# A change to a kernel

A Trainium2 kernel in raw Bass. Each change is traced through the code before it is run; then its result is given, and at the end why.

## The inputs

From the reference program:

~~~python
D_MODEL = 1024
BATCH = 1
SEQ = 1024
DEPTH = 1
CHUNK = 64
D_MLSTM = D_MODEL // 2
D_POOL = D_MODEL - D_MLSTM
N_HEADS = 4
HEAD_DIM = D_MLSTM // N_HEADS
CONV_WIDTH = 4
POOL_WINDOWS = (2, 4, 8, 16)
N_POOL_GROUPS = len(POOL_WINDOWS)
POOL_GROUP_DIM = D_POOL // N_POOL_GROUPS
N_EXPERT_GROUPS = 4
EXPERTS_PER_GROUP = 8
N_EXPERTS = N_EXPERT_GROUPS * EXPERTS_PER_GROUP
TOP_K = 2
D_EXPERT = D_MODEL // 2
MOE_BLOCK = 128
EPS = 1e-6
COL_U = 0
COL_V = COL_U + D_MLSTM
COL_O = COL_V + D_MLSTM
COL_I = COL_O + D_MLSTM
COL_F = COL_I + N_HEADS
COL_P = COL_F + N_HEADS
IN_COLS = COL_P + D_POOL
N_MIXERS = 3
N_HEADS_2 = 16
HEAD_DIM_2 = D_MODEL // N_HEADS_2
Q_BLOCK = 128
SG_CHUNK = 128
SG_WIDTH = D_MODEL
SG_GROUPS = 8
SG_GROUP_DIM = SG_WIDTH // SG_GROUPS
CONV_WIDTH_2 = 31
D_FF = 4 * D_MODEL
N_A = (DEPTH + 2) // N_MIXERS
N_B = (DEPTH + 1) // N_MIXERS
N_C = DEPTH // N_MIXERS
_drawn_inputs = setup_inputs
def setup_inputs(seed=0):
    out = dict(first_inputs(seed))
    for name, value in second_inputs(seed + 1).items():
        if name != "x":
            out[name + "_2"] = value
    return out
def setup_inputs(seed=0):
    import zlib
    import numpy as np
    out = dict(_drawn_inputs(seed))
    spreads = {}
    factors = {'b_igate': 200.0,
     'mlstm_norm_g': 3.845,
     'b_pool': 3.77,
     'b_router_group': 4.393,
     'b_router_expert': 4.141,
     'final_g': 2.733,
     'norm_mix_2': 7.982,
     'fox_q_norm_2': 8.0,
     'fox_k_norm_2': 8.0,
     'norm_mlp_2': 8.0}
    for name, (base, spread) in spreads.items():
        noise = np.random.default_rng([zlib.crc32(name.encode()), seed]).standard_normal(out[name].shape)
        drawn = base * np.exp(spread * noise) if base else spread * noise
        out[name] = jnp.asarray(drawn.astype(out[name].dtype))
    for name, factor in factors.items():
        out[name] = (out[name] * factor).astype(out[name].dtype)
    return out
~~~

## The kernel

This version passes the check below. Parts that the changes do not touch are left out, as marked.

~~~python
from contextlib import ExitStack
import concourse.bass as bass
from concourse import mybir
F32 = mybir.dt.float32
F32R = mybir.dt.float32r
I32 = mybir.dt.int32
U32 = mybir.dt.uint32
BF16 = mybir.dt.bfloat16
ALU = mybir.AluOpType
ACT = mybir.ActivationFunctionType
X = mybir.AxisListType.X
P = 128
S = 1024
D = 1024
TT = S // P
KT = D // P
HALF = 512
# ... lines 18 to 31 left out
MAXB = S * 2 // P + NE
HF = 16
DH = 64
PAIRS = HF // 2
FF = 4096
FB = FF // HALF
LATE = 6 * D + 2 * P
def build(nc, a, out):
    top = ExitStack()
    with top:
        def sbuf(ctx, name, shape, dt=F32):
            return ctx.enter_context(nc.sbuf_tensor(name, shape, dt))
        sems = []
        def phase(f, *more, free=True):
            def sem(name):
                sems.append(nc.alloc_semaphore(name))
                return sems[-1]
            f(nc, a, sbuf, sem, psum, bank, ident, ones, mhalf, mods, *more)
            if free:
                nc.clear_and_free_semaphores(sems)
                nc.all_engine_barrier()
                sems.clear()
        psum = top.enter_context(nc.psum_tensor("psum", [P, 8, HALF], F32))
        bank = [psum[:, i, :] for i in range(8)]
        ident = sbuf(top, "ident", [P, P])
        ones = sbuf(top, "ones", [P, P])
        mhalf = sbuf(top, "minus_half", [P, 1])
        mods = nc.dram_tensor("modulation_rows", [12, D], F32, kind="Internal").ap()
        normed_dram = nc.dram_tensor("normed_rows", [S, D], F32, kind="Internal").ap()
        moe_dram = nc.dram_tensor("expert_rows", [MAXB * P, D], F32, kind="Internal").ap()
        f_dram = nc.dram_tensor("log_forget_sums", [HF, S], F32, kind="Internal").ap()
        heads_dram = nc.dram_tensor("heads_outputs", [D, S], F32, kind="Internal").ap()
        rows_dram = (nc.dram_tensor("decay_rows", [TT, HM * P], F32, kind="Internal").ap(),
                     nc.dram_tensor("inter_rows", [TT, HM * P], F32, kind="Internal").ap(),
# ... lines 66 to 71 stand in the diff
            phase(mixer, x1_dram, normed_dram, moe_dram, rows_dram, chosen)
            late = sbuf(xs, "late_rows", [P, LATE])
            rows_i = sbuf(xs, "slot_rows", [P, 2, TT], I32)
            gate2 = sbuf(xs, "token_gates", [P, TT, 2])
            w_qkv = sbuf(xs, "w_qkv", [P, KT // 2, 3 * P])
# ... lines 77 to 88 stand in the diff
    DM = HM * P
    decay_dram, inter_dram, aprev_dram = rows_dram
    gl8, gm8, em8, oh, mem, io = chosen
    with ExitStack() as ctx:
# ... lines 93 to 99 left out
        hTh = sbuf(ctx, "mix_hT_high", [P, KT, S], F32R)
        hTl = sbuf(ctx, "mix_hT_low", [P, KT, S], F32R)
# ... lines 102 to 136 left out
        wl = [sem("x_w0"), sem("x_w1")]
        s_hi, s_lo, mm, ev, cv, pc, z, s_vt, s_vc, s_sl = [sem("x_" + n) for n in
# ... lines 139 to 145 left out
        s_ma, s_ms, s_me, s_mw = [sem("m_" + n) for n in ("acc", "sums", "row", "stored")]
# ... lines 147 to 155 left out
        r_z, r_abs, r_ln, r_ch, r_exp, r_st, r_tr, r_pk = [sem("g_" + n) for n in
            ("mask", "abs", "log", "chain", "exp", "stored", "turned", "columns")]
# ... lines 158 to 165 left out
        woh, wol = hTh, hTl
# ... lines 167 to 174 left out
        xt, xn = acc, bt
# ... lines 176 to 186 left out
        n_x1, n_sq, n_e, n_rs, n_sc, n_xn, n_tr, n_ht, n_lg, n_lc, n_gain, n_ch = [sem("norm_" + n) for n in
# ... lines 188 to 190 left out
        NT = len(tiles)
        first = {kind: [t[0] for t in tiles].index(kind) for kind in "ugpvo"}
        groups = [(0, 0), (1, 0), (0, 1), (1, 1)] + [(n, hf) for n in range(2, NT) for hf in range(2)]
# ... lines 194 to 196 left out
        quota = [8, 4, 4, 4, 4] + [7] * (NT - 5)
        until = [min(NP, sum(quota[:n + 1])) for n in range(NT)]
# ... lines 199 to 209 left out
        with nc.Block() as block:
            @block.sync
            def _(sp):
# ... lines 213 to 221 left out
                def weights(n):
                    kind, m, at = tiles[n]
                    if n >= 2:
                        sp.wait_ge(s_lo, n - 1)
                    if kind == "g":
                        for g in range(2):
                            sp.dma_start(wb[:, n % 2, :, 32 * g:32 * g + HM], w_in_pk[:, :, at + HM * g:at + HM * (g + 1)]).then_inc(wl[n % 2], 16)
                    else:
                        sp.dma_start(wb[:, n % 2], w_in_pk[:, :, at:at + P]).then_inc(wl[n % 2], 16)
# ... lines 231 to 242 left out
                def out_weights(n):
                    k = wo_ks[n]
                    sp.dma_start(wo_raw[n], a["w_out"][0, k * P:(k + 1) * P, :]).then_inc(d_wo[n], 16)
# ... lines 246 to 299 left out
                sp.wait_ge(s_lo, NT - 1)
                sp.dma_start(grow, mods[GATE_A:GATE_A + 1, :].to_broadcast([P, D])).then_inc(d_gate, 16)
# ... lines 302 to 306 left out
                sp.dma_start(shift2, mods[SHIFT_F:SHIFT_F + 1, :].to_broadcast([P, D])).then_inc(d_rows, 16)
                sp.wait_ge(s_lo, NT)
# ... lines 309 to 314 left out
                sp.dma_start(scale2, mods[SCALE_F:SCALE_F + 1, :].to_broadcast([P, D])).then_inc(d_rows, 16)
# ... lines 316 to 319 left out
                for i in range(1, TT + 2):
                    if i >= 2:
                        sp.wait_ge(n_x1, i - 1)
                        sp.dma_start(x1_dram[(i - 2) * P:(i - 1) * P, :], xt[:, i % 2, :]).then_inc(d_x1[i % 2], 16)
                    if 1 <= i < TT - 1:
                        rows(i + 1)
                    if i >= 2:
                        sp.wait_ge(n_xn, i - 1)
                        sp.dma_start(normed_dram[(i - 2) * P:(i - 1) * P, :], xn[:, i % 2, :]).then_inc(d_xn[i % 2], 16)
# ... lines 329 to 335 left out
            def _(pool):
                pool.memset(bt[:], 0.0).then_inc(z, 1)
                pool.memset(zrow[:], 0.0).then_inc(z, 1)
                pool.memset(ones[:], 1.0).then_inc(idm, 1)
                pool.memset(ident[:], 0.0).then_inc(idm, 1)
                pool.memset(mhalf[:], -0.5).then_inc(idm, 1)
# ... lines 342 to 348 left out
                for t in range(TT):
# ... lines 350 to 352 left out
                    pool.tensor_tensor(stat[:, t, 1:2], stat[:, t, 0:1], mhalf[:], ALU.pow).then_inc(s_rs, 1)
# ... lines 354 to 364 left out
                for g in range(HM):
# ... lines 366 to 376 left out
                    pool.tensor_tensor(pp[:, g, :], src, pp[:, g, :], ALU.subtract).then_inc(p_sum, 1)
# ... lines 378 to 1056 left out
def moe(nc, a, sbuf, sem, psum, bank, ident, ones, mhalf, mods, x1_dram, normed_dram, moe_dram, late, rows_i, gate2, w_qkv, idb, cm, chosen):
    gl8, gm8, em8, oh, mem, io = chosen
    with ExitStack() as ctx:
# ... lines 1060 to 1062 left out
        WE = KT * DE
# ... lines 1064 to 1070 left out
        with ExitStack() as c2:
            wh = sbuf(c2, "w_high", [P, 2, WE], F32R)
            wl = sbuf(c2, "w_low", [P, 2, WE], F32R)
            xg = sbuf(c2, "gathered", [P, 2, D])
            hTh = sbuf(c2, "block_hT_high", [P, KT, P], F32R)
            hTl = sbuf(c2, "block_hT_low", [P, KT, P], F32R)
# ... lines 1077 to 1155 left out
            with nc.Block() as block:
                @block.sync
                def _(sp):
# ... lines 1159 to 1169 left out
                    for n, row in enumerate((mods[GATE_F:GATE_F + 1, :], a["final_g"].rearrange("(o n) -> o n", o=1), a["norm_mix_2"],
                                             mods[6 + SHIFT_A:7 + SHIFT_A, :], mods[6 + SCALE_A:7 + SCALE_A, :])):
                        sp.dma_start(late[:, n * D:(n + 1) * D], row.to_broadcast([P, D])).then_inc(t_gr, 16)
# ... lines 1173 to 1196 left out
                    for g in range(3):
                        sp.dma_start(w_qkv[:, :, g * P:(g + 1) * P], w_pk[:, 0:4, g * D:g * D + P]).then_inc(t_wq, 16)
                    sp.wait_ge(t_fg, 2)
                    for t in range(2):
                        sp.dma_start(late[:, (4 + t) * D:(5 + t) * D], x1_dram[t * P:(t + 1) * P, :]).then_inc(t_x1, 16)
# ... lines 1202 to 1204 left out
                def _(pool):
# ... lines 1206 to 1237 left out
                    def evacuate(n, u, left):
# ... lines 1239 to 1241 left out
                        if left >= 2:
# ... lines 1243 to 1245 left out
                            pool.dma_start(moe_dram[bass.ds(n * P, P), :], ob[:, u, :]).then_inc(s_out[u], 16)
# ... lines 1247 to 1249 left out
                    for u in range(2):
                        pool.dma_start(moe_dram[u * P:u * P + 1, :], x1_dram[0:1, :]).then_inc(s_out[u], 16)
                    pool.wait_ge(t_gr, 80)
                    pool.tensor_tensor(late[:, 4 * D:5 * D], late[:, 4 * D:5 * D], late[:, 2 * D:3 * D], ALU.mult).then_inc(t_fg, 1)
                    cf = late[:, 6 * D:6 * D + P]
                    pool.memset(cf, 0.0).then_inc(t_cz, 1)
                    pool.tensor_copy(idb[:], ident[:]).then_inc(t_cz, 1)
# ... lines 1257 to 1260 left out
                    pool.tensor_copy(cm[:], cf).then_inc(t_cz, 1)
                    pool.wait_ge(t_fg, 1)
                    pool.tensor_tensor(late[:, 2 * D:3 * D], late[:, 2 * D:3 * D], late[:, 4 * D:5 * D], ALU.add).then_inc(t_fg, 1)
# ... lines 1264 to 1270 left out
                def _(pe):
# ... lines 1272 to 1298 left out
                    pe.transpose(bank[2][0:1, 0:P], bcol[:], ident[:]).then_inc(t_bt, 1)
# ... lines 1300 to 1342 left out
                def _(act):
                    def high_h(m):
# ... lines 1345 to 1347 left out
                        act.activation(hTh[:].rearrange("p k t -> p (k t)"), turned, ACT.Copy).then_inc(s_hh, 1)
# ... lines 1349 to 1359 left out
                    def step(n, u, left):
# ... lines 1361 to 1363 left out
                        act.activation(gTh[:], bank[4].rearrange("p (j t) -> p j t", t=P), ACT.Copy).then_inc(s_gh, 1)
# ... lines 1365 to 1376 left out
                        if left >= 1:
                            act.wait_ge(s_us, down_at(n, left) * 2 + 2)
                            act.wait_ge(s_out[u], n * 8 + (16 - 8 * u))
                            act.activation(ob[:, u, 0:HALF], bank[5], ACT.Copy)
                            act.activation(ob[:, u, HALF:D], bank[6], ACT.Copy).then_inc(s_ob, 1)
                        if left == 0:
                            act.wait_ge(s_om, n)
                            act.sem_inc(s_own2, 1)
                            act.dma_start(moe_dram[bass.ds(n * P - P, P), :], ob[:, 1 - u, :]).then_inc(s_last, 16)
                            act.wait_ge(s_ob, n + 2)
                            act.sem_inc(s_own2, 1)
                            act.dma_start(moe_dram[bass.ds(n * P, P), :], ob[:, u, :]).then_inc(s_last, 16)
# ... lines 1389 to 1391 left out
                def _(dve):
                    def low_h(m):
                        dve.wait_ge(s_hh, m + 1)
                        dve.tensor_tensor(hTl[:].rearrange("p k t -> p (k t)"), turned,
                                          hTh[:].rearrange("p k t -> p (k t)").bitcast(F32), ALU.subtract).then_inc(s_hl, 1)
# ... lines 1397 to 1405 left out
                    dve.tensor_tensor(gex[:], gl8[:, :, 0:EG], over(gm8[:, :, 0], EG), ALU.subtract).then_inc(t_go, 1)
                    dve.tensor_tensor(ed[:], em8[:, :, 1], em8[:, :, 0], ALU.subtract).then_inc(t_go, 1)
# ... lines 1408 to 1412 left out
                    link(dve.tensor_scalar(nb[:], rest[:], WHOLE, float(P), ALU.subtract, ALU.mult))
# ... lines 1414 to 1417 left out
                    link(dve.tensor_tensor(starts[:], ends[:], nb[:], ALU.subtract))
# ... lines 1419 to 1426 left out
                    link(dve.tensor_scalar(blk[:], blk[:], WHOLE, float(P), ALU.subtract, ALU.mult))
                    dve.tensor_tensor(pos[:], row[:], blk[:], ALU.subtract).then_inc(t_row, 1)
# ... lines 1429 to 1438 left out
                    dve.tensor_copy(rows_i[:], row[:]).then_inc(t_ch, 1)
# ... lines 1440 to 1446 left out
                    link(dve.reciprocal(gate2[:, :, 0], er[:]))
                    link(dve.tensor_tensor(gate2[:, :, 1], gate2[:, :, 0], ed[:], ALU.mult))
# ... lines 1449 to 1454 left out
                    def step(n, u, left):
# ... lines 1456 to 1460 left out
                        dve.tensor_tensor(gTl[:], bank[4].rearrange("p (j t) -> p j t", t=P), gTh[:].bitcast(F32), ALU.subtract).then_inc(s_gl, 1)
# ... lines 1462 to 1469 left out
                        if left == 0:
# ... lines 1471 to 1473 left out
                            dve.tensor_tensor(ob[:, u, :], psum[:, 5:7, :].rearrange("p b n -> p (b n)"), grow, ALU.mult).then_inc(s_ob, 1)
                    over_blocks(dve, step)
def split_mm(pe, out, stationary, moving, start, stop):
    (sh, sl), (mh, ml) = stationary, moving
# ... lines 1478 to 1485 stand in the diff
        with ExitStack() as c2:
            W3 = 3 * P
            QUADS = TT // 2
            NG = PAIRS * 2 * QUADS
            NT = PAIRS * TT
            NB = NT // 2
            wh = sbuf(c2, "w_qkv_high", [P, KT, W3 + HF], F32R)
            wl = sbuf(c2, "w_qkv_low", [P, KT, W3 + HF], F32R)
# ... lines 1494 to 1506 left out
            F = late[:, 0:2 * S].rearrange("p (h s) -> p h s", h=2)
            pe_ = late[:, 2 * S:2 * S + 11 * P]
            po_ = late[:, 2 * S + 11 * P:2 * S + 26 * P]
            o = late[:, 2 * S + 26 * P:3 * S + 26 * P]
# ... lines 1511 to 1513 left out
            with ExitStack() as early:
                r0 = sbuf(early, "result0", [P, 2, D])
                r1 = sbuf(early, "result1", [P, 2, D])
                zr = sbuf(early, "final_rows", [P, 2, D])
                x3rd = sbuf(early, "third_rows", [P, D])
                junk = sbuf(early, "squares", [P, D])
# ... lines 1520 to 1525 left out
            final, fgain, fshift = [late[:, n * D:(n + 1) * D] for n in range(1, 4)]
            xr = (late[:, 4 * D:5 * D], late[:, 5 * D:6 * D], x3rd[:])
# ... lines 1528 to 1533 left out
            s_wf, s_wfh, s_wfl, s_lz, s_ft, s_fx, s_fa, s_fe, s_fl, s_fm, s_fs, s_fst = [sem("v_" + n) for n in
                ("wforget", "high", "low", "logits", "turned", "rows", "abs", "exp", "ln", "log_forget", "sums", "stored")]
            s_la = sem("v_last")
            turned = [psum[:, b:b + 2, :].rearrange("p b (k t) -> p (b k) t", t=P) for b in (0, 2)]
            s_gain, s_gn, s_c = sem("a_gain"), sem("a_gain_scaled"), sem("a_consts")
            s_w, s_wh, s_wl = sem("a_w_loaded"), sem("a_w_high"), sem("a_w_low")
            s_pj, s_raw, s_vh, s_vl = sem("a_projected"), sem("a_qk_rows"), sem("a_v_high"), sem("a_v_low")
# ... lines 1541 to 1547 stand in the diff
            def number(n, blocks):
                for b in range(blocks if 0 <= n < NG else 0):
                    y_block[n, b] = len(y_block)
                    z_block[n, b] = len(z_block) + len(z_batch)
            def number_batch(m):
# ... lines 1553 to 1572 left out
            with nc.Block() as block:
                @block.sync
                def _(sp):
# ... lines 1576 to 1581 left out
                    def forget(i, h):
                        if i >= 1:
                            sp.wait_ge(s_add, 16 * (i - 1) + 8 * h + 8)
                        sp.dma_start(F[:, h, :], f_dram[2 * i + h:2 * i + h + 1, :].to_broadcast([P, S])).then_inc(s_f[h], 16)
                    def residual(t):
                        if t >= 3:
                            sp.wait_ge(s_tr, t - 2)
                        sp.dma_start(xr[t % 3], x1_dram[t * P:(t + 1) * P, :]).then_inc(s_x1[t % 3], 16)
                    def forget_half(c):
                        at = slice(c * HALF, (c + 1) * HALF)
                        sp.wait_ge(s_fs, c + 1)
                        sp.dma_start(f_dram[:, at], fr[:, 1, :]).then_inc(s_fst, 16)
# ... lines 1594 to 1596 left out
                        for h in range(2):
                            sp.dma_start(F[:, h, at], f_dram[h:h + 1, at].to_broadcast([P, HALF])).then_inc(s_f[h], 16)
                    def store(t):
                        sp.wait_ge(s_xo, t + 1)
                        sp.dma_start(x2_dram[t * P:(t + 1) * P, :], zr[:, t % 2, :]).then_inc(s_xs[t % 2], 16)
# ... lines 1602 to 1628 left out
                    for i in range(PAIRS):
                        if i + 1 < PAIRS:
                            forget(i + 1, 0)
                            forget(i + 1, 1)
# ... lines 1633 to 1641 stand in the diff
                        if t >= 2:
                            pool.wait_ge(s_x2, t - 1)
                        for k, r in enumerate((r0, r1)):
                            pool.indirect_dma_start(r[:, t % 2, :], None, moe_dram,
                                                    bass.IndirectOffsetOnAxis(ap=rows_i[:, k, t:t + 1], axis=0)).then_inc(s_g[k][t % 2], 16)
                    def rstd(t):
# ... lines 1648 to 1653 left out
                        pool.tensor_tensor(stat[:, t, 2:4], stat[:, t, 0:2], mhalf[:].to_broadcast([P, 2]), ALU.pow).then_inc(s_rt, 1)
                    def root(m):
# ... lines 1656 to 1660 left out
                        pool.tensor_tensor(ss[:, m % 2, :], ss[:, m % 2, :], mhalf[:].to_broadcast([P, 8]), ALU.pow).then_inc(s_rq, 1)
                    def clear_even():
                        pool.memset(kl[0][:].bitcast(F32), 0.0).then_inc(s_c, 1)
                    def clear_odd():
                        for u in range(2):
                            pool.wait_ge(s_xs[u], 16 * (TT // 2))
                        pool.memset(kl[1][:].bitcast(F32), 0.0).then_inc(s_kz, 1)
                    gather(0)
                    gather(1)
# ... lines 1670 to 1681 stand in the diff
                    root(0)
                    rstd(5)
                    rstd(6)
                    rstd(7)
# ... lines 1686 to 1698 left out
                def _(pe):
                    def turn_rows(t):
# ... lines 1701 to 1703 left out
                        for k in range(KT):
                            ins = pe.transpose(turned[t % 2][:, k, :], xr[t % 3][:, k:D:KT], ident[:])
                        ins.then_inc(s_tr, 1)
                    def turn_forget(c):
# ... lines 1708 to 1710 left out
                        for t in range(4):
                            ins = pe.transpose(bank[7][0:HF, t * P:(t + 1) * P], lz[:, 4 * c + t, :], ident[:])
                        ins.then_inc(s_ft, 1)
                    def project(q, ks):
                        if not 0 <= q < NT:
# ... lines 1716 to 1722 left out
                        for k in ks:
# ... lines 1724 to 1728 left out
                            ins = split_mm(pe, bank[4][:, 0:cols], (hTh[:, k, at], hTl[:, k, at]), (wh[:, k, 0:cols], wl[:, k, 0:cols]), k == 0, k == KT - 1)
                            if k % 4 == 3:
                                ins.then_inc(s_pj, 1)
                    def logits(n, u):
# ... lines 1733 to 1739 left out
                        if u == 0:
                            pe.wait_ge(s_hi, z_batch[4 * i + g] + 1)
                            pe.wait_ge(s_lo, z_batch[4 * i + g] + 1)
# ... lines 1743 to 1750 left out
                        pe.matmul(bank[b + c // HALF][:, m - P:m], idb[:], cm[:], start=False, stop=True).then_inc(s_lg, 1)
                    def turn_probs(n, b):
# ... lines 1753 to 1756 left out
                        if z >= 2:
                            pe.wait_ge(s_hi, z - 1)
                            pe.wait_ge(s_lo, z - 1)
                        if b == 0:
                            pe.wait_ge(s_p, 2 * n + 2)
                        for s in (2 * b, 2 * b + 1):
                            for u in range(2):
# ... lines 1764 to 1766 left out
                                ins = pe.transpose(bank[5 + z % 2][:, at:at + P], probs(n, u)[:, s * P:(s + 1) * P], ident[:])
                        ins.then_inc(s_t, 1)
                    def weigh(n, b):
# ... lines 1770 to 1774 left out
                        if b == 0 and n >= 1:
                            pe.wait_ge(s_o, n)
                        if b == 0 and n == 0:
                            pe.wait_ge(s_fx, 2)
                        pe.wait_ge(s_lo, z_block[n, b] + 1)
# ... lines 1780 to 1788 left out
                    def turn_batch(m):
# ... lines 1790 to 1792 left out
                        if z >= 2:
                            pe.wait_ge(s_hi, z - 1)
                            pe.wait_ge(s_lo, z - 1)
# ... lines 1796 to 1960 left out
                def _(act):
                    def high_weights(m):
# ... lines 1963 to 1965 left out
                        if i >= 1:
                            act.wait_ge(s_pj, 2 * (TT * i - 1) + c + 1)
                        act.activation(wh[:, 4 * c:4 * c + 4, 0:W3], w[:], ACT.Copy).then_inc(s_wh, 1)
# ... lines 1969 to 1975 left out
                    def high_probs(n, b):
# ... lines 1977 to 1985 left out
                        act.activation(pTh[:, y % 2, 0:width], bank[5 + z % 2][:, 0:width], ACT.Copy).then_inc(s_hi, 1)
                    def copy_out(n):
# ... lines 1988 to 1991 left out
                        if g == 0 and h == 0 and i >= 1:
                            act.wait_ge(s_st, 16 * i)
# ... lines 1994 to 2233 left out
                def _(dve):
# ... lines 2235 to 2319 left out
                    def first_result(t):
# ... lines 2321 to 2323 left out
                        dve.scalar_tensor_tensor(xr[t % 3], r0[:, t % 2, :], gate2[:, t, 0:1], xr[t % 3], ALU.mult, ALU.add).then_inc(s_mg, 1)
                    def second_result(t):
                        dve.wait_ge(s_g[1][t % 2], 16 * (t // 2) + 16)
                        dve.wait_ge(s_mg, t + 1)
                        dve.scalar_tensor_tensor(xr[t % 3], r1[:, t % 2, :], gate2[:, t, 1:2], xr[t % 3], ALU.mult, ALU.add).then_inc(s_x2, 1)
# ... lines 2329 to 2333 left out
                    def low_rows(t):
                        dve.wait_ge(s_hh, t + 1)
                        dve.tensor_tensor(hTl[:, :, t * P:(t + 1) * P], turned[t % 2], hTh[:, :, t * P:(t + 1) * P].bitcast(F32), ALU.subtract).then_inc(s_hl, 1)
# ... lines 2337 to 2353 left out
                    def forget_min(c):
                        dve.wait_ge(s_fl, c + 1)
                        dve.scalar_tensor_tensor(fr[:, 0, :], fr[:, 0, :], 0.0, fr[:, 1, :], ALU.min, ALU.subtract).then_inc(s_fm, 1)
# ... lines 2357 to 2584 left out
                    for n in range(3 * QUADS, NG + QUADS, QUADS):
                        fresh = n % TT == 0 and 0 <= n and n // TT + 1 < PAIRS
# ... lines 2587 to 2630 left out
                        add_out(n + 1)
                        low_probs(n + 2, 1)
                        inverted(n + 3, 0)
                        v_low(n + 10)
                        inverted(n + 3, 1)
# ... lines 2636 to 2642 stand in the diff
    o_d = o_dram.rearrange("(k p) n -> p k n", p=P)
    w_d = a["fox_w_out_2"][0].rearrange("(k p) n -> p k n", p=P)
# ... lines 2645 to 2655 stand in the diff
            shift = sbuf(early, "n_shift", [P, D])
# ... lines 2657 to 2663 stand in the diff
        w2l = sbuf(c2, "w_mlp_out_low", [P, 2, D], F32R)
        gTh = sbuf(c2, "hiddenT_high", [P, 2, S], F32R)
# ... lines 2666 to 2673 stand in the diff
        n_gain, n_sq, n_e, n_rs, n_sc, n_sh, n_tr, n_hi, n_lo = [sem("n_" + n) for n in
            ("gain", "square", "eps", "rstd", "scaled", "shifted", "turned", "high", "low")]
        l1, l2, s_gr = sem("h_w1"), sem("h_w2"), sem("h_gate_row")
        s_own, s_out = sem("h_carrier"), sem("h_stored")
        s_w1h, s_w1l, s_w2s, s_w2h, s_w2l = [sem("h_" + n) for n in ("w1_high", "w1_low", "w2_scaled", "w2_high", "w2_low")]
        s_h, s_rl, s_sq, s_gh, s_gl, s_o, s_r = [sem("h_" + n) for n in ("hidden", "relu", "squared", "g_high", "g_low", "out", "residual")]
        groups = [(0, 0), (1, 0), (0, 1), (1, 1)]
        def turned(t):
            return psum[:, 4 + 2 * (t % 2):6 + 2 * (t % 2), :].rearrange("p b (k t) -> p (b k) t", t=P)
        def over_blocks(eng, body):
            with eng.Fori(0, NB // 2 - 1) as i:
                for u in range(2):
                    body(i * 2 + u, u, False)
            for u in range(2):
                body(NB - 2 + u, u, u == 1)
# ... lines 2689 to 2699 stand in the diff
                        sp.dma_start(sq[:], mods[6 + SCALE_F:7 + SCALE_F, :].to_broadcast([P, D])).then_inc(s_row, 16)
                        sp.dma_start(shift[:], mods[6 + SHIFT_F:7 + SHIFT_F, :].to_broadcast([P, D])).then_inc(s_row, 16)
                sp.dma_start(x3[:], x2_dram.rearrange("(t p) n -> p t n", p=P)).then_inc(s_x, 16)
                sp.wait_ge(s_lo, 2 * KT)
                sp.dma_start(w1[:], w1_d[:, :, 0:W]).then_inc(l1, 16)
                sp.wait_ge(s_m, NO)
                sp.dma_start(w2[:], w2_d[:, 0:2, :]).then_inc(l2, 16)
                sp.dma_start(frow[:], mods[6 + GATE_F:7 + GATE_F, :].to_broadcast([P, D])).then_inc(s_gr, 16)
                def load(n, u, last):
# ... lines 2709 to 2712 left out
                    sp.dma_start(w1[:], w1_d[:, :, bass.ds(n * W + W, W)]).then_inc(l1, 16)
# ... lines 2714 to 2717 left out
                for t in range(TT):
                    sp.wait_ge(s_r, (NB - 1) * NO + 2 * t + 2 + 4)
                    sp.dma_start(out[0, t * P:(t + 1) * P, :], x3[:, t, :]).then_inc(s_out, 16)
                sp.wait_ge(s_out, 16 * TT)
            @block.gpsimd
            def _(pool):
                for t in range(TT):
# ... lines 2725 to 2727 left out
                    pool.tensor_tensor(stat[:, t, 1:2], stat[:, t, 0:1], mhalf[:], ALU.pow).then_inc(n_rs, 1)
            @block.tensor
            def _(pe):
                pe.sem_inc(s_h, 1)
                pe.sem_inc(s_o, 1)
                def mixed(j, b, k):
                    t, hf = divmod(j, 2)
                    rows, at = slice(t * P, (t + 1) * P), slice(hf * HALF, (hf + 1) * HALF)
                    return split_mm(pe, bank[b], (hTh[:, k, rows], hTl[:, k, rows]), (wh[:, k, at], wl[:, k, at]), k == 0, k == KT - 1)
                def turn_rows(t):
# ... lines 2738 to 2740 left out
                    for k in range(KT):
                        ins = pe.transpose(turned(t)[:, k, :], xn[:, t % 2, k:D:KT], ident[:])
                    ins.then_inc(n_tr, 1)
                for k in range(KT):
                    pe.wait_ge(s_lo, 2 * k + 2)
# ... lines 2746 to 2765 left out
                def products(n, u, last):
                    first = isinstance(n, int) and n == 0
                    pe.wait_ge(s_w1l, n + 2)
                    for g, (m, hf) in enumerate(groups):
# ... lines 2770 to 2775 left out
                        for k in range(KT):
                            ins = split_mm(pe, bank[g], (w1h[:, u, k, m * P:(m + 1) * P], w1l[:, u, k, m * P:(m + 1) * P]),
                                           (hTh[:, k, at], hTl[:, k, at]), k == 0, k == KT - 1)
# ... lines 2779 to 2782 left out
                    for j in range(NO):
# ... lines 2784 to 2792 left out
                        ins.then_inc(s_o, 1)
# ... lines 2794 to 2801 left out
            def _(act):
                act.sem_inc(s_rl, 4)
                def square(t):
# ... lines 2805 to 2807 left out
                    act.activation(sq[:], x3[:, t, :], ACT.Square, accum_out=stat[:, t, 0:1]).then_inc(n_sq, 1)
                def high_rows(t):
                    act.wait_ge(n_tr, t + 1)
                    act.wait_ge(s_m, 2 * t + 2)
                    act.activation(hTh[:, :, t * P:(t + 1) * P], turned(t), ACT.Copy).then_inc(n_hi, 1)
                def high1(n, u):
                    act.wait_ge(l1, n * 16 + 16)
                    act.activation(w1h[:, u], w1[:], ACT.Copy).then_inc(s_w1h, 1)
                def step(n, u, last):
                    act.wait_ge(s_w2s, n + 1)
                    act.wait_ge(s_o, n * NO + 1)
                    act.activation(w2h[:], w2[:], ACT.Copy).then_inc(s_w2h, 1)
                    for g in range(5):
# ... lines 2821 to 2823 left out
                            act.activation(rl[:, g % 2, :], bank[g], ACT.Relu).then_inc(s_rl, 1)
                        if g >= 1:
                            m, hf = groups[g - 1]
                            act.wait_ge(s_sq, n * 4 + g + 2)
                            act.activation(gTh[:, m, hf * HALF:(hf + 1) * HALF], gf[:, (g - 1) % 2, :], ACT.Copy).then_inc(s_gh, 1)
# ... lines 2829 to 2838 stand in the diff
                square(2)
                square(3)
                high_rows(0)
                high_rows(1)
                square(4)
# ... lines 2844 to 2856 left out
            def _(dve):
# ... lines 2858 to 2862 left out
                def add_mix(t):
                    for hf in range(2):
# ... lines 2865 to 2871 left out
                        dve.tensor_tensor(x3[:, t, at], x3[:, t, at], mix[:, j % 2, :], ALU.add).then_inc(s_res, 1)
                def scaled_rows(t):
# ... lines 2874 to 2876 left out
                    dve.scalar_tensor_tensor(xn[:, t % 2, :], x3[:, t, :], stat[:, t, 1:2], gain[:], ALU.mult, ALU.mult).then_inc(n_sc, 1)
                    dve.wait_ge(n_sc, t + 1)
                    dve.tensor_tensor(xn[:, t % 2, :], xn[:, t % 2, :], shift[:], ALU.add).then_inc(n_sh, 1)
                def low_rows(t):
                    dve.wait_ge(n_hi, t + 1)
                    dve.tensor_tensor(hTl[:, :, t * P:(t + 1) * P], turned(t), hTh[:, :, t * P:(t + 1) * P].bitcast(F32), ALU.subtract).then_inc(n_lo, 1)
                def low1(n, u):
                    dve.wait_ge(s_w1h, n + 1)
                    dve.tensor_tensor(w1l[:, u], w1[:], w1h[:, u].bitcast(F32), ALU.subtract).then_inc(s_w1l, 1)
                def step(n, u, last):
                    dve.wait_ge(l2, n * 16 + 16)
                    dve.tensor_tensor(w2[:], w2[:], frow[:].unsqueeze(1).to_broadcast([P, 2, D]), ALU.mult).then_inc(s_w2s, 1)
                    dve.wait_ge(s_w2h, n + 1)
                    dve.tensor_tensor(w2l[:], w2[:], w2h[:].bitcast(F32), ALU.subtract).then_inc(s_w2l, 1)
                    for g in range(5):
# ... lines 2892 to 2895 left out
                        if g >= 1:
                            m, hf = groups[g - 1]
                            dve.wait_ge(s_gh, n * 4 + g)
                            dve.tensor_tensor(gTl[:, m, hf * HALF:(hf + 1) * HALF], gf[:, (g - 1) % 2, :],
                                              gTh[:, m, hf * HALF:(hf + 1) * HALF].bitcast(F32), ALU.subtract).then_inc(s_gl, 1)
                    for j in range(NO):
                        t, hf = divmod(j, 2)
                        at = slice(hf * HALF, (hf + 1) * HALF)
                        if j == NO // 2 and not last:
                            low1(n + 1, 1 - u)
                        dve.wait_ge(s_o, n * NO + j + 2)
# ... lines 2907 to 2915 stand in the diff
                dve.wait_ge(s_x, 16)
                add_mix(0)
                add_mix(1)
                add_mix(2)
                add_mix(3)
# ... lines 2921 to 2958 left out
~~~

## The check

Each version is built for the chip and then run in the instruction-level simulator with its race detector on. The run must end, and the outputs must be finite and agree with the reference within bounds. A version can fail by a data race, a semaphore race, a deadlock, NaN or inf, wrong values, a read of memory that it has not written, or a refusal by the build. The simulator fills memory that was never written with NaN and refuses most reads of bytes that still belong to an earlier tile.

## Change 1, to the kernel above

~~~diff
--- before.py
+++ after.py
@@ -66,6 +66,7 @@
                      nc.dram_tensor("state_decays", [1, TT * HM], F32, kind="Internal").ap())
         x1_dram = nc.dram_tensor("first_residual", [S, D], F32, kind="Internal").ap()
         x2_dram = nc.dram_tensor("second_residual", [S, D], F32, kind="Internal").ap()
+        stored = nc.alloc_semaphore("heads_stored")
         with ExitStack() as xs:
             chosen = (sbuf(xs, "group_logits", [P, TT, 8]), sbuf(xs, "group_max", [P, TT, 8]), sbuf(xs, "expert_max", [P, TT, 8]),
                       sbuf(xs, "expert_onehot", [P, 2, TT, NE], BF16), sbuf(xs, "membership", [P, TT, NE], BF16), sbuf(xs, "iota_32", [P, NE]))
@@ -77,12 +78,19 @@
             idb = sbuf(xs, "ident_bf16", [P, P], BF16)
             cm = sbuf(xs, "causal_bf16", [P, P], BF16)
             phase(moe, x1_dram, normed_dram, moe_dram, late, rows_i, gate2, w_qkv, idb, cm, chosen)
-            phase(attention, x1_dram, moe_dram, x2_dram, f_dram, heads_dram, late, rows_i, gate2, w_qkv, idb, cm, free=False)
+            with ExitStack() as ahead:
+                sbuf(ahead, "ahead_offset", [P, D // 2])
+                w_ahead = sbuf(ahead, "fox_w_out_ahead", [P, 2, D])
+                o_ahead = sbuf(ahead, "fox_out_o_ahead", [P, 2, D])
+            phase(attention, x1_dram, moe_dram, x2_dram, f_dram, heads_dram, late, rows_i, gate2, w_qkv, idb, cm, stored, w_ahead, o_ahead, free=False)
         with ExitStack() as xs:
             x3 = sbuf(xs, "x3", [P, TT, D])
+            frow = sbuf(xs, "mlp_gate_row", [P, D])
+            w1 = sbuf(xs, "w_mlp_in", [P, KT, 2 * P])
+            xn = sbuf(xs, "n_xn", [P, 2, D])
             hTh = sbuf(xs, "hT_high", [P, KT, S], F32R)
             hTl = sbuf(xs, "hT_low", [P, KT, S], F32R)
-            phase(fox_out_mlp, x2_dram, heads_dram, x3, hTh, hTl, out)
+            phase(fox_out_mlp, x2_dram, heads_dram, x3, frow, w1, xn, hTh, hTl, stored, w_ahead, o_ahead, out)
 def mixer(nc, a, sbuf, sem, psum, bank, ident, ones, mhalf, mods, x1_dram, normed_dram, moe_dram, rows_dram, chosen):
     w_in = a["w_in"][0]
     w_in_pk = w_in.rearrange("(p k) n -> p k n", k=KT)
@@ -1478,8 +1486,9 @@
     pe.matmul(out, sh, mh, start=start, stop=False)
     pe.matmul(out, sh, ml, start=False, stop=False)
     return pe.matmul(out, sl, mh, start=False, stop=stop)
-def attention(nc, a, sbuf, sem, psum, bank, ident, ones, mhalf, mods, x1_dram, moe_dram, x2_dram, f_dram, o_dram, late, rows_i, gate2, w, idb, cm):
+def attention(nc, a, sbuf, sem, psum, bank, ident, ones, mhalf, mods, x1_dram, moe_dram, x2_dram, f_dram, o_dram, late, rows_i, gate2, w, idb, cm, s_st, w_ahead, o_ahead):
     w_pk = a["fox_w_in_2"][0].rearrange("(p k) n -> p k n", k=KT)
+    w_out = a["fox_w_out_2"][0]
     with ExitStack() as outer:
         hTh = sbuf(outer, "fox_hT_high", [P, KT, S], F32R)
         hTl = sbuf(outer, "fox_hT_low", [P, KT, S], F32R)
@@ -1541,7 +1550,7 @@
             s_sq, s_ss, s_e, s_rq, s_qn = sem("a_square"), sem("a_sums"), sem("a_eps"), sem("a_rstd"), sem("a_qk_normed")
             s_lg, s_add, s_ex, s_rc, s_p = sem("a_logits"), sem("a_forgotten"), sem("a_exp"), sem("a_recip"), sem("a_probs")
             s_t, s_hi, s_lo, s_pv = sem("a_turned"), sem("a_turned_high"), sem("a_turned_low"), sem("a_pv")
-            s_oc, s_o, s_st = sem("a_out_copied"), sem("a_out_added"), sem("a_out_stored")
+            s_oc, s_o, s_ah = sem("a_out_copied"), sem("a_out_added"), sem("a_ahead")
             s_f = [sem("a_F0"), sem("a_F1")]
             heads = range(0, NG + QUADS, QUADS)
             z_block, z_batch, y_block = {}, {}, {}
@@ -1633,9 +1642,15 @@
                         for m in (2 * i + 5, 2 * i + 6):
                             if m < 2 * PAIRS:
                                 weights(m)
+                        if i == PAIRS - 1:
+                            sp.wait_ge(s_pj, 2 * NT)
+                            sp.wait_ge(s_st, 32)
+                            for k in range(2):
+                                sp.dma_start(o_ahead[:, k, :], o_dram[k * P:(k + 1) * P, :]).then_inc(s_ah, 16)
+                                sp.dma_start(w_ahead[:, k, :], w_out[k * P:(k + 1) * P, :]).then_inc(s_ah, 16)
                         sp.wait_ge(s_o, 8 * i + 8)
                         sp.dma_start(o_dram[i * P:(i + 1) * P, :], o[:]).then_inc(s_st, 16)
-                    sp.wait_ge(s_st, 16 * PAIRS)
+                    sp.wait_ge(s_ah, 64)
                 @block.gpsimd
                 def _(pool):
                     def gather(t):
@@ -1670,12 +1685,12 @@
                     gather(2)
                     rstd(0)
                     gather(3)
-                    clear_even()
                     rstd(1)
                     gather(4)
                     rstd(2)
                     rstd(3)
                     gather(5)
+                    clear_even()
                     gather(6)
                     rstd(4)
                     gather(7)
@@ -2636,7 +2651,7 @@
                         share(n + 3, 0)
                         low_probs(n + 2, 2)
                         share(n + 3, 1)
-def fox_out_mlp(nc, a, sbuf, sem, psum, bank, ident, ones, mhalf, mods, x2_dram, o_dram, x3, hTh, hTl, out):
+def fox_out_mlp(nc, a, sbuf, sem, psum, bank, ident, ones, mhalf, mods, x2_dram, o_dram, x3, frow, w1, xn, hTh, hTl, s_st, w_ahead, o_ahead, out):
     W = 2 * P
     NB = FF // W
     NO = 2 * TT
@@ -2645,11 +2660,9 @@
     w1_d = a["w_mlp_in_2"][0].rearrange("(p k) n -> p k n", k=KT)
     w2_d = a["w_mlp_out_2"][0].rearrange("(f p) n -> p f n", p=P)
     with ExitStack() as c2:
-        w1 = sbuf(c2, "w_mlp_in", [P, KT, W])
         with ExitStack() as early:
             wh = sbuf(early, "fox_w_out_high", [P, KT, D], F32R)
             wl = sbuf(early, "fox_w_out_low", [P, KT, D], F32R)
-            xn = sbuf(early, "n_xn", [P, 2, D])
             mix = sbuf(early, "fox_mix", [P, 2, HALF])
             grow = sbuf(early, "fox_gate_row", [P, D])
             gain = sbuf(early, "n_gain", [P, D])
@@ -2657,7 +2670,6 @@
             sq = sbuf(early, "n_sq", [P, D])
             stat = sbuf(early, "n_stat", [P, TT, 2])
         w2 = sbuf(c2, "w_mlp_out", [P, 2, D])
-        frow = sbuf(c2, "mlp_gate_row", [P, D])
         w1h = sbuf(c2, "w_mlp_in_high", [P, 2, KT, W], F32R)
         w1l = sbuf(c2, "w_mlp_in_low", [P, 2, KT, W], F32R)
         w2h = sbuf(c2, "w_mlp_out_high", [P, 2, D], F32R)
@@ -2666,8 +2678,9 @@
         gTl = sbuf(c2, "hiddenT_low", [P, 2, S], F32R)
         rl = sbuf(c2, "relu", [P, 2, HALF])
         gf = sbuf(c2, "relu_squared", [P, 2, HALF])
-        wraw = w1[:].rearrange("p k n -> p (k n)").rearrange("p (u n) -> p u n", u=2)
-        oraw = xn
+        w_late = w1[:].rearrange("p k n -> p (k n)").rearrange("p (u n) -> p u n", u=2)
+        w_of = [w_ahead[:, k, :] if k < 2 else w_late[:, k % 2, :] for k in range(KT)]
+        o_of = [o_ahead[:, k, :] if k < 2 else xn[:, k % 2, :] for k in range(KT)]
         o_t, w_t = (hTh, hTl), (wh, wl)
         s_lo_, s_lw_ = [sem("p_load_o0"), sem("p_load_o1")], [sem("p_load_w0"), sem("p_load_w1")]
         s_x, s_row, s_hi, s_lo, s_m, s_g, s_res = [sem("p_" + n) for n in ("x2", "rows", "high", "low", "mm", "gated", "residual")]
@@ -2689,11 +2702,12 @@
         with nc.Block() as block:
             @block.sync
             def _(sp):
-                for k in range(KT):
-                    if k >= 2:
-                        sp.wait_ge(s_lo, 2 * (k - 1))
-                    sp.dma_start(oraw[:, k % 2, :], o_d[:, k, :]).then_inc(s_lo_[k % 2], 16)
-                    sp.dma_start(wraw[:, k % 2, :], w_d[:, k, :]).then_inc(s_lw_[k % 2], 16)
+                for k in range(2, KT):
+                    sp.wait_ge(s_lo, 2 * (k - 1))
+                    if k == KT - 1:
+                        sp.wait_ge(s_st, 16 * PAIRS)
+                    sp.dma_start(o_of[k], o_d[:, k, :]).then_inc(s_lo_[k % 2], 16)
+                    sp.dma_start(w_of[k], w_d[:, k, :]).then_inc(s_lw_[k % 2], 16)
                     if k == 2:
                         sp.dma_start(grow[:], mods[6 + GATE_A:7 + GATE_A, :].to_broadcast([P, D])).then_inc(s_row, 16)
                         sp.dma_start(gain[:], a["norm_mlp_2"].to_broadcast([P, D])).then_inc(s_row, 16)
@@ -2829,10 +2843,12 @@
                     if not last:
                         high1(n + 1, 1 - u)
                 for k in range(KT):
-                    act.wait_ge(s_lo_[k % 2], 16 * (k // 2 + 1))
-                    act.activation(hTh[:, k, :], oraw[:, k % 2, :], ACT.Copy).then_inc(s_hi, 1)
-                    act.wait_ge(s_lw_[k % 2], 16 * (k // 2 + 1))
-                    act.activation(wh[:, k, :], wraw[:, k % 2, :], ACT.Copy).then_inc(s_hi, 1)
+                    if k >= 2:
+                        act.wait_ge(s_lo_[k % 2], 16 * (k // 2))
+                    act.activation(hTh[:, k, :], o_of[k], ACT.Copy).then_inc(s_hi, 1)
+                    if k >= 2:
+                        act.wait_ge(s_lw_[k % 2], 16 * (k // 2))
+                    act.activation(wh[:, k, :], w_of[k], ACT.Copy).then_inc(s_hi, 1)
                 act.wait_ge(n_gain, 1)
                 square(0)
                 square(1)
@@ -2907,9 +2923,9 @@
                         dve.tensor_tensor(x3[:, t, at], x3[:, t, at], bank[4 + j % 4], ALU.add).then_inc(s_r, 1)
                 for k in range(KT):
                     dve.wait_ge(s_hi, 2 * k + 1)
-                    dve.tensor_tensor(hTl[:, k, :], oraw[:, k % 2, :], hTh[:, k, :].bitcast(F32), ALU.subtract).then_inc(s_lo, 1)
+                    dve.tensor_tensor(hTl[:, k, :], o_of[k], hTh[:, k, :].bitcast(F32), ALU.subtract).then_inc(s_lo, 1)
                     dve.wait_ge(s_hi, 2 * k + 2)
-                    dve.tensor_tensor(wl[:, k, :], wraw[:, k % 2, :], wh[:, k, :].bitcast(F32), ALU.subtract).then_inc(s_lo, 1)
+                    dve.tensor_tensor(wl[:, k, :], w_of[k], wh[:, k, :].bitcast(F32), ALU.subtract).then_inc(s_lo, 1)
                 dve.wait_ge(s_row, 64)
                 dve.scalar_tensor_tensor(gain[:], sq[:], 1.0, gain[:], ALU.add, ALU.mult).then_inc(n_gain, 1)
                 dve.wait_ge(n_gain, 1)
~~~

### Trace

1. Hunks in order.
- Driver: new semaphore `stored`, outside the `sems` list. A short-lived stack holds `ahead_offset`, `w_ahead` and `o_ahead`, and closes before attention. The second `xs` gains `frow`, `w1` and `xn` between `x3` and `hTh`.
- Attention: `s_st` becomes a parameter, `s_ah` is new, and at `i == 7` four DMAs fill the ahead buffers. The last wait is now `s_ah` 64 instead of `s_st` 128. `clear_even()` moves after `gather(5)`.
- MLP: `w1`, `xn`, `frow` leave `c2`/`early`. `w_of`/`o_of` choose ahead or late buffers. SP loads k = 2..7, with an `s_st` wait at k = 7. ACT waits become `16 * (k // 2)` for k >= 2, and DVE operands are renamed.

2. Where do the ahead buffers lie? Bytes per partition after the top tensors: `chosen` 256+256+256+1024+512+128 = 2432; `late` 25600 gives 28032; `rows_i` and `gate2` 64 each give 28160; `w_qkv` 6144 gives 34304; `idb` and `cm` 512 give 34816. `ahead_offset` adds 2048, so `w_ahead` is 36864..45056 and `o_ahead` is 45056..53248. In the second `xs`, `x3` is 0..32768, `frow` ends at 36864, `w1` is 36864..45056 and `xn` is 45056..53248. The two pairs coincide exactly, so slot k of the ahead buffers equals slot k of `w_late`/`xn`. All sizes are multiples of 64 bytes, so small alignment leaves this intact.

3. Are these bytes in use during attention? Its first allocation is `fox_hT_high`, 34816..67584, which covers both. The handles outlive their stack, as `wh`, `wl` and `mix` of `early` do in the passing kernel; addresses are what count. `hTh` is read by `split_mm` in `project`. Each q gives two increments, at k = 3 and k = 7, and NT = 8*8 = 64, so `sp.wait_ge(s_pj, 2 * NT)` = 128 is met only by the last projection. The Trainium skill's TensorE page says matmuls complete in program order, so every PE read is finished. The DVE read of `hTh` in `low_rows` feeds `hTl`, which those projections consume; the PE wait on it stands in left-out lines.

4. Can SP stall for ever at `s_pj` 128? Weights: `2 * i + 5, 2 * i + 6` reach m = 15 at i = 5, and F rows for pair 7 are issued at i = 6. Only store 7 stands behind the new waits, and no projection needs it. This place cannot lock.

5. Is o_dram rows 0..255 landed before it is read back? ACT waits `s_st >= 16 * i` before pair i overwrites `o`, and SP issues store i after `s_o >= 8 * i + 8`. Hence store i goes out only after stores 0..i-1 have all landed. Intermediate counts are never mixed, and `s_st >= 32` means stores 0 and 1. The DMA page warns about two DMAs in flight sharing a semaphore; here there is never more than one on `s_st`. The four on `s_ah` are waited at their full total, 64.

6. Store 7 may still be in flight when the block ends. Its source `o` is late elements 5376..6400, bytes 2432+21504 = 23936..28032, inside the new `x3`. The first writer of `x3` is the SP load after the k loop. At k = 7 SP has passed `sp.wait_ge(s_st, 16 * PAIRS)` = 128, so the store has landed. `o_d[:, 7, :]` is read after the same wait. Rows for k = 2..6 belong to stores 2..6, landed before store 7 was issued (step 5). The early loads of `grow`, `gain`, `sq` and `shift` go far above 32768.

7. ACT at k = 0 reads `o_of[0]` with no wait. What orders it after the DMA? SP waited `s_ah` 64 inside the attention block. The remaining link is the block's end. For other phases `clear_and_free_semaphores(sems)` comes directly after the block and before `all_engine_barrier()`, which would race with waits if the block end did not join the engines. The join therefore supplies the order here, though its code is not printed.

8. MLP counts. SP k = 2 waits `s_lo >= 2`: DVE has subtracted both o and w of k = 0, each after ACT's `s_hi`. It then overwrites slot 0. k = 3 waits 4 for slot 1, k = 7 waits 12. ACT: k = 2 and 3 expect 16, k = 4 expects 32, k = 6 and 7 expect 48; three loads per parity give 48. `w1` reloads after `s_lo` 16, and DVE's `xn` writes follow its own k loop. Rows `k * P` onward match `(k p) n -> p k n`.

9. Overlays in `c2` move. The base is now 116 KiB. Early: wh 116..148, wl ..180, mix ..184, grow ..188, gain ..192, shift ..196, sq ..200, then `stat`. Late: w2 116..124, w1h ..140, w1l ..156, w2h ..164, w2l ..172, gTh ..180, gTl ..188, rl ..192, gf ..196. New pairs: gTl over grow, rl over gain, gf over shift. Does ACT write `rl` while DVE still reads `gain`? ACT's step first waits `s_w2s >= 1`, which comes from DVE's step 0, after the preamble with its `scaled_rows`. gTl is written by DVE only behind its `s_gh` wait, whose ACT increments follow that same `s_w2s` wait, and the `gf` writer is left out; `rl`, which `gf` squares, already follows those reads. `w1h` still lies on `wh` only, as before (116..132 in 104..136), so its order against mix matmuls is the same one. `w2` and its neighbours wait `s_m` NO.

10. Space: 116 + 64 + 20 = 200 KiB plus 64 bytes and about 1 KiB of top tensors, near 201 KiB against about 208 usable. It fits, with nearly 7 KiB spare.

11. `clear_even` later: could `gather(4)`, `gather(5)` or `rstd(3)` need it? Those wait on residual work (`s_x2`) and statistics. The first normed k needs `root(0)`, which stays after `clear_even` on Pool, so a `kl[0]` write by normed k comes later. The other `s_c` users are left out.

12. Operands: all new transfers are F32 DRAM to SBUF on the SP queue, without cast. `stored` is never cleared, and nothing in this kernel waits on it again. One more live semaphore is a small growth.

13. Weighing: the riskiest access is ACT's unwaited read of `o_ahead` at k = 0, closed by `sp.wait_ge(s_ah, 64)` plus the block join. Next is store 7 against `x3`, closed by `sp.wait_ge(s_st, 16 * PAIRS)`. No fault followed from the printed lines, so a pass is expected; the left-out `s_c` waits are the residual risk.

Verdict before the run: it passes the check (chance of passing: 85 in 100).

### Result

The version passed the check. It also gave the right result on a Trainium2 chip.

## Why change 1 passed

A near version read memory that it had not written, or went out of bounds:

~~~text
RuntimeError: Attempt to read data for sbuf tensor n_xn (id: 138) accessed memory that's potentially conflicting with
  - fox_out_o_ahead (line 43, 
~~~

From that version to this one (the hunks that bear on the fault; 3 others are left out):

~~~diff
--- before.py
+++ after.py
@@ -79,5 +79,9 @@
             cm = sbuf(xs, "causal_bf16", [P, P], BF16)
             phase(moe, x1_dram, normed_dram, moe_dram, late, rows_i, gate2, w_qkv, idb, cm, chosen)
-            phase(attention, x1_dram, moe_dram, x2_dram, f_dram, heads_dram, late, rows_i, gate2, w_qkv, idb, cm, stored, free=False)
+            with ExitStack() as ahead:
+                sbuf(ahead, "ahead_offset", [P, D // 2])
+                w_ahead = sbuf(ahead, "fox_w_out_ahead", [P, 2, D])
+                o_ahead = sbuf(ahead, "fox_out_o_ahead", [P, 2, D])
+            phase(attention, x1_dram, moe_dram, x2_dram, f_dram, heads_dram, late, rows_i, gate2, w_qkv, idb, cm, stored, w_ahead, o_ahead, free=False)
         with ExitStack() as xs:
             x3 = sbuf(xs, "x3", [P, TT, D])
@@ -1483,12 +1487,8 @@
     pe.matmul(out, sh, ml, start=False, stop=False)
     return pe.matmul(out, sl, mh, start=False, stop=stop)
-def attention(nc, a, sbuf, sem, psum, bank, ident, ones, mhalf, mods, x1_dram, moe_dram, x2_dram, f_dram, o_dram, late, rows_i, gate2, w, idb, cm, s_st):
+def attention(nc, a, sbuf, sem, psum, bank, ident, ones, mhalf, mods, x1_dram, moe_dram, x2_dram, f_dram, o_dram, late, rows_i, gate2, w, idb, cm, s_st, w_ahead, o_ahead):
     w_pk = a["fox_w_in_2"][0].rearrange("(p k) n -> p k n", k=KT)
     w_out = a["fox_w_out_2"][0]
     with ExitStack() as outer:
-        with ExitStack() as ahead:
-            sbuf(ahead, "ahead_offset", [P, D // 2])
-            w_ahead = sbuf(ahead, "fox_w_out_ahead", [P, 2, D])
-            o_ahead = sbuf(ahead, "fox_out_o_ahead", [P, 2, D])
         hTh = sbuf(outer, "fox_hT_high", [P, KT, S], F32R)
         hTl = sbuf(outer, "fox_hT_low", [P, KT, S], F32R)
@@ -2679,6 +2679,7 @@
         rl = sbuf(c2, "relu", [P, 2, HALF])
         gf = sbuf(c2, "relu_squared", [P, 2, HALF])
-        wraw = w1[:].rearrange("p k n -> p (k n)").rearrange("p (u n) -> p u n", u=2)
-        oraw = xn
+        w_late = w1[:].rearrange("p k n -> p (k n)").rearrange("p (u n) -> p u n", u=2)
+        w_of = [w_ahead[:, k, :] if k < 2 else w_late[:, k % 2, :] for k in range(KT)]
+        o_of = [o_ahead[:, k, :] if k < 2 else xn[:, k % 2, :] for k in range(KT)]
         o_t, w_t = (hTh, hTl), (wh, wl)
         s_lo_, s_lw_ = [sem("p_load_o0"), sem("p_load_o1")], [sem("p_load_w0"), sem("p_load_w1")]
@@ -2845,8 +2846,8 @@
                     if k >= 2:
                         act.wait_ge(s_lo_[k % 2], 16 * (k // 2))
-                    act.activation(hTh[:, k, :], oraw[:, k % 2, :], ACT.Copy).then_inc(s_hi, 1)
+                    act.activation(hTh[:, k, :], o_of[k], ACT.Copy).then_inc(s_hi, 1)
                     if k >= 2:
                         act.wait_ge(s_lw_[k % 2], 16 * (k // 2))
-                    act.activation(wh[:, k, :], wraw[:, k % 2, :], ACT.Copy).then_inc(s_hi, 1)
+                    act.activation(wh[:, k, :], w_of[k], ACT.Copy).then_inc(s_hi, 1)
                 act.wait_ge(n_gain, 1)
                 square(0)
@@ -2923,7 +2924,7 @@
                 for k in range(KT):
                     dve.wait_ge(s_hi, 2 * k + 1)
-                    dve.tensor_tensor(hTl[:, k, :], oraw[:, k % 2, :], hTh[:, k, :].bitcast(F32), ALU.subtract).then_inc(s_lo, 1)
+                    dve.tensor_tensor(hTl[:, k, :], o_of[k], hTh[:, k, :].bitcast(F32), ALU.subtract).then_inc(s_lo, 1)
                     dve.wait_ge(s_hi, 2 * k + 2)
-                    dve.tensor_tensor(wl[:, k, :], wraw[:, k % 2, :], wh[:, k, :].bitcast(F32), ALU.subtract).then_inc(s_lo, 1)
+                    dve.tensor_tensor(wl[:, k, :], w_of[k], wh[:, k, :].bitcast(F32), ALU.subtract).then_inc(s_lo, 1)
                 dve.wait_ge(s_row, 64)
                 dve.scalar_tensor_tensor(gain[:], sq[:], 1.0, gain[:], ALU.add, ALU.mult).then_inc(n_gain, 1)
~~~

In the fused MLP phase, the k = 0 and 1 tiles are read from bytes that DMAs filled during attention. Counted from the end of the top tensors, `o_ahead` occupies 45056..53248 and `xn` the same range; `w_ahead` and `w1` share 36864..45056. The near version had the same two-buffer layout, but ACT and DVE read k = 0 and 1 through `oraw = xn` and `wraw`. The simulator refused: the read of `n_xn` conflicts with `fox_out_o_ahead`. Equal addresses are not enough for the checker; for most reads, these ACT and DVE reads among them, the last writer's tensor must be the one read. This rule comes from the message and from the stated check on bytes of an earlier tile. The message prints only the `n_xn` side; that the `w1` side would be refused too is likely, not run.

This version takes the handles into both phases, and `o_of = [o_ahead[:, k, :] if k < 2 else xn[:, k % 2, :] for k in range(KT)]` with the matching `w_of` reads each tile through the tensor that wrote it. From k = 2 the DMA writes `xn` and `w_late` and the readers use those names. The slot change is ordered by `sp.wait_ge(s_lo, 2 * (k - 1))`: the old tile has been read twice by then. Landing is ordered by `sp.wait_ge(s_ah, 64)` before attention's block ends.

The trace in hindsight. The forecast was right. Steps 2, 7 and 8 carry it: identical ranges, landing before the first unwaited read, and slot reuse.
Step 3 is false in "addresses are what count": the near run refused `n_xn` at the very address of `o_ahead`, so the tensor read through counts too. Step 13 therefore never named the ownership risk that `o_of` and `w_of` close.
Step 7 inferred the block join; step 11 and the `hTl` part of step 3 rested on left-out lines. The pass settles in the simulator those doubts and the later `clear_even()`, and it shows that the tensors of step 10 fit; the chip run gave the right result as well.

To carry over. When a change prefetches into bytes that a later phase allocates under another name, check for each slot that the first read goes through the tensor that wrote it, besides checking that the addresses match and the transfer has landed.
